# A change to a kernel

A Trainium2 kernel in raw Bass. Each change is traced through the code before it is run; then its result is given, and at the end why.

## The inputs

From the reference program:

~~~python
D_MODEL = 2048
BATCH = 1
SEQ = 512
DEPTH = 1
DEC_BATCH = 8
DEC_SEQ = 8
PAST_LEN = 2048
PAGE_SIZE = 128
ATT_HEADS = 16
ATT_HEAD_DIM = 64
D_ATT = ATT_HEADS * ATT_HEAD_DIM
Q_BLOCK = 128
D_SSM = D_MODEL
SSM_HEAD_DIM = 64
SSM_HEADS = D_SSM // SSM_HEAD_DIM
SSM_GROUPS = 8
SSM_STATE = 128
CONV_WIDTH = 4
CONV_DIM = D_SSM + 2 * SSM_GROUPS * SSM_STATE
SSD_CHUNK = 128
PEER_HEADS = 8
N_KEYS = 128
N_EXPERTS = N_KEYS * N_KEYS
PK_DIM = 256
PK_HALF = PK_DIM // 2
PK_TOPK = 16
PEER_BLOCK = 128
IN_SIZES = (D_ATT, D_ATT, D_ATT, ATT_HEADS, D_SSM, CONV_DIM, SSM_HEADS, D_MODEL, D_MODEL)
N_IN = 3 * D_ATT + ATT_HEADS + D_SSM + CONV_DIM + SSM_HEADS + 2 * D_MODEL
DEEPNORM_ALPHA = (2 * DEPTH) ** 0.25
DEEPNORM_BETA = (8 * DEPTH) ** -0.25
NORM_EPS = 1e-5
CACHE_FORGET_BIAS = 7.0
kernel_name = 'fox_mamba2_peer_hybrid_step'
~~~

The reference program's inputs, by name, type and shape:

~~~text
x_prompt: float32 [1, 512, 2048]
x_sample: float32 [8, 8, 2048]
cache_k: float32 [1, 160, 128, 16, 64]
cache_v: float32 [1, 160, 128, 16, 64]
cache_logf: float32 [1, 160, 128, 16]
state_ssm: float32 [1, 8, 32, 64, 128]
state_conv: float32 [1, 8, 3, 4096]
page_table: int32 [8, 16]
w_in: float32 [1, 2048, 13360]
b_fgate: float32 [1, 16]
conv_w: float32 [1, 4, 4096]
conv_b: float32 [1, 4096]
dt_bias: float32 [1, 32]
a_log: float32 [1, 32]
d_skip: float32 [1, 32]
ssm_norm_w: float32 [1, 2048]
w_br_att: float32 [1, 1024, 2048]
w_br_ssm: float32 [1, 2048, 2048]
w_out: float32 [1, 2048, 2048]
ln1_g: float32 [1, 2048]
ln1_b: float32 [1, 2048]
w_query: float32 [1, 2048, 2048]
sub_keys: float32 [1, 8, 2, 128, 128]
expert_u: float32 [1, 16384, 2048]
expert_v: float32 [1, 16384, 2048]
ln2_g: float32 [1, 2048]
ln2_b: float32 [1, 2048]
~~~

## The kernel

This version passes the check below. Parts that the changes do not touch are left out, as marked.

~~~python
from contextlib import ExitStack
import concourse.bass as bass
from concourse import mybir
F32 = mybir.dt.float32
F32R = mybir.dt.float32r
I32 = mybir.dt.int32
U32 = mybir.dt.uint32
ALU = mybir.AluOpType
ACT = mybir.ActivationFunctionType
AX = mybir.AxisListType.X
ds = bass.ds
P = 128
D = 2048
KT = D // P
TP, NB, TB = 512, 8, 8
TS = NB * TB
T = TP + TS
HALF = T // 2
AH, DH = 16, 64
DA = AH * DH
SH, SG, SR, SN = 32, 8, 4, 128
PAGES, PAGE = 16, 128
# ... lines 23 to 28 stand in the diff
MISC, Q0, K0, X0, B0, C0, Z0, GA0, GS0 = 0, 1, 9, 17, 33, 41, 49, 65, 81
NT = 97
TT = [(i * P, min(P, T - i * P)) for i in range(5)]
class Tools:
# ... lines 33 to 35 left out
    def pool_sem(self, name):
        return self.whole.enter_context(self.nc.semaphore(name))
    def sem(self, name):
        self.sems.append(self.ctx.enter_context(self.nc.semaphore(name)))
        return self.sems[-1]
# ... lines 41 to 45 left out
    def clear_last(self, pool):
        for s in self.last_sems:
            pool.sem_clear(s)
    def close(self):
        with self.nc.Block() as block:
            @block.gpsimd
            def _(pool):
# ... lines 53 to 64 left out
        sb = lambda n, s, d=F32: ctx.enter_context(nc.sbuf_tensor(n, s, d))
# ... lines 66 to 76 left out
def project_and_prompt(nc, tl, io, dr, early):
    RING = 4
# ... lines 79 to 92 left out
    with ExitStack() as ctx:
        sb = lambda n, s, d=F32: ctx.enter_context(nc.sbuf_tensor(n, s, d))
# ... lines 95 to 97 left out
        wh = sb("a_wh", [P, 2, KT * P], F32R)
        wl = sb("a_wl", [P, 2, KT * P], F32R)
        out = sb("a_out", [P, RING, T])
        vout = sb("a_vout", [P, 2, 5, 512])
        acc = ctx.enter_context(nc.psum_tensor("a_acc", [P, 8, 512], F32))
# ... lines 103 to 105 left out
        w_in = [tl.sem(f"a_w_in{s}") for s in range(RING)]
        wh_out = tl.sem("a_wh_out")
        w_split = tl.sem("a_w_split")
        item_done = tl.sem("a_item_done")
# ... lines 110 to 191 left out
        with nc.Block() as block:
            @block.sync
            def _(sp):
# ... lines 195 to 232 left out
                    sp.dma_start(w[:, it % RING, :], io["w_in"][ds(tile_of(r, t), 1)].rearrange("a p k n -> (a p) (k n)")
                                 ).then_inc(w_in[it % RING], 16)
# ... lines 235 to 243 left out
            def _(pe):
# ... lines 245 to 330 left out
            def _(act):
# ... lines 332 to 334 left out
                def split(it):
                    act.wait_ge(w_in[it % RING], 16 * (it // RING) + 16)
                    if it >= 2:
                        act.wait_ge(item_done, it - 1)
                    nc.scalar.copy(wh[:, it % 2, :], w[:, it % RING, :]).then_inc(wh_out, 1)
# ... lines 340 to 454 left out
            def _(dve):
# ... lines 456 to 459 left out
                def split(it, count):
                    dve.wait_ge(wh_out, count)
                    v.tensor_tensor(wl[:, it % 2, :], w[:, it % RING, :], wh[:, it % 2, :], ALU.subtract).then_inc(w_split, 1)
# ... lines 463 to 631 left out
            def _(pool):
# ... lines 633 to 689 left out
def mamba_and_samples(nc, tl, io, dr, early):
# ... lines 691 to 697 left out
    with ExitStack() as ctx:
        sb = lambda n, s, d=F32: ctx.enter_context(nc.sbuf_tensor(n, s, d))
# ... lines 700 to 738 left out
        st = sb("e_st", [P, 16])
# ... lines 740 to 757 left out
        y_out = tl.sem("c_y_out")
# ... lines 759 to 765 left out
        root_out = tl.sem("c_root_out")
# ... lines 767 to 793 left out
        with nc.Block() as block:
            @block.sync
            def _(sp):
# ... lines 797 to 801 left out
                def load_sums(g):
                    for i in range(SR):
                        row = dr["cs"][SR * g + i:SR * g + i + 1, :]
# ... lines 805 to 854 left out
            def _(pool):
# ... lines 856 to 882 left out
            def _(dve):
# ... lines 884 to 916 left out
                def after_matrix(g, c):
# ... lines 918 to 933 left out
                    elif c < 4:
                        for i in range(SR):
                            cols = slice(64 * i, 64 * i + 64)
                            v.scalar_tensor_tensor(hT[:, k, cols], hT[:, k, cols], cd[:, k, i, c:c + 1], p_s[:, cols], ALU.mult, ALU.add)
                    dve.drain().then_inc(h_out, 1)
                def sample_states(g, u):
                    k = g % 2
                    bank = (p_s, p_tok)[u % 2]
                    dve.wait_ge(u_out, 4 * g + u + 1)
                    for b in (2 * u, 2 * u + 1):
                        for i in range(SR):
                            cols = slice(64 * i, 64 * i + 64)
# ... lines 946 to 961 left out
                def normed(g):
# ... lines 963 to 1057 left out
            def _(act):
# ... lines 1059 to 1100 left out
            def _(pe):
# ... lines 1102 to 1139 left out
                def sample_states(g, u):
                    bank = (p_s, p_tok)[u % 2]
# ... lines 1142 to 1166 left out
                def scores(b, u):
# ... lines 1168 to 1172 left out
                    bank = e_ps[:, u, :]
# ... lines 1174 to 1184 left out
                    nc.tensor.matmul(bank, sel[:, b, :], rev[:, 512 * u:512 * u + 512], start=False, stop=True,
                                     skip_group_check=True).then_inc(s_out, 1)
# ... lines 1187 to 1250 left out
def front(nc, tl, io, dr, kept):
    NTL = D // P
    KA = DA // P
    W = KT * P
    RW = 3
    S = 2 * PH
    M1, M2, O1, Q1 = 0, NTL // 2, NTL // 2 + NTL, NTL // 2 + 3 * NTL
    ITEMS = Q1 + 2 * NTL
# ... lines 1259 to 1261 left out
    with ExitStack() as ctx:
        place = lambda c, n, s, d=F32: c.enter_context(nc.sbuf_tensor(n, s, d))
        sb = lambda n, s: place(ctx, n, s)
        def over(*named):
            with ExitStack() as c:
                return [place(c, *one) for one in named]
        (_, qt, sk, s1, tv, ti, tf, bv, bi, ba, bf, ex, ef, _, ei, gt, iota, _, xT) = over(
# ... lines 1269 to 1272 left out
            ("f_skip3", [P, 1176]), ("f_xT", [P, KT, 3 * P]))
        kept.qt, kept.sk, kept.ei, kept.gt, kept.iota, kept.xT = qt, sk, ei, gt, iota, xT
        xa, = over(("f_xa", [P, KA, T]))
        qo, = over(("f_qo", [P, 4, NX1]))
        mixH, = over(("f_mixH", [P, KT, T], F32R))
        xal = place(ctx, "f_xal", [P, KA, T], F32R)
        xah = place(ctx, "f_xah", [P, KA, T], F32R)
        xs, = over(("f_xs", [P, KT, T]))
        x1hA, = over(("f_x1hA", [P, KT, 2 * P], F32R))
        rr, x1T = over(("f_rr", [P, 5, D]), ("f_x1T", [P, KT, T]))
# ... lines 1283 to 1289 stand in the diff
        w, = over(("f_w", [P, RW, W]))
# ... lines 1291 to 1303 stand in the diff
        xl_out = tl.sem("f_xl_out")
# ... lines 1305 to 1310 stand in the diff
        gate_in = [tl.sem(f"f_gate_in{k}") for k in range(4)]
        gate_out = tl.sem("f_gate_out")
        mixed = tl.sem("f_mixed")
# ... lines 1314 to 1319 stand in the diff
        squares = tl.sem("f_squares")
        var_out = tl.sem("f_var_out")
        root_out = tl.sem("f_root_out")
        rstd_out = tl.sem("f_rstd_out")
        scaled = tl.sem("f_scaled")
        normed = tl.sem("f_normed")
# ... lines 1326 to 1330 left out
        q_stored = [tl.pool_sem(f"f_q_stored{k}") for k in range(4)]
        tok_stored = tl.pool_sem("f_tok_stored")
        turned_stored = [tl.pool_sem(f"f_turned_stored{j}") for j in range(5)]
        keys_in = tl.sem("f_keys_in")
        iota_in = tl.sem("f_iota_in")
        kept_in = tl.sem("f_kept_in")
# ... lines 1337 to 1339 left out
        def out_bank(g, c, i):
            return 2 * (c % 2) + i if g == 0 else ((4, 5, 0), (1, 2, 3))[c % 2][i]
# ... lines 1342 to 1345 left out
        SCORES_AT = (Q1 + NTL - 2, Q1 + NTL + 1)
        ROUTE_FROM = Q1 + NTL + 1
        TURN_AT.update({Q1 + 7 + u: [8 + 2 * u, 9 + 2 * u] for u in range(6)})
        with nc.Block() as block:
            @block.sync
            def _(sp):
                def load_item(i):
                    if i >= RW:
                        sp.wait_ge(item_done, i - RW + 1)
                    if i < M2:
                        src = io["w_ba"][2 * i:2 * i + 2].rearrange("a p k c -> p a (k c)")
                        dst = w[:, i % RW, :].rearrange("p (a n) -> p a n", a=2)
                    elif i < O1:
                        src, dst = io["w_bs"][i - M2].rearrange("p k c -> p (k c)"), w[:, i % RW, :]
                    elif i < Q1:
                        g, c, q = out_of(i)
                        src = io["w_out"][:, 4 * q:4 * q + 4, c * 512:c * 512 + 512]
                        dst = w[:, i % RW, :].rearrange("p (k n) -> p k n", n=512)
                    else:
                        src, dst = io["w_query"][(i - Q1) % NTL].rearrange("p k n -> p (k n)"), w[:, i % RW, :]
                    sp.dma_start(dst, src).then_inc(w_in[i % RW], 16)
                def load_gate(s):
                    if s >= 4:
                        sp.wait_ge(mixed, s - 3)
# ... lines 1370 to 1378 stand in the diff
                    load_gate(s)
                for q in range(4):
                    sp.dma_start(xs[:, 4 * q:4 * q + 4, :], dr["mT"][4 * q:4 * q + 4].rearrange("a p n -> p a n")).then_inc(xs_in[q], 16)
                load_item(2)
                sp.dma_start(ident[:, :], io["ident"]).then_inc(const_in, 16)
                for i in range(RW, ITEMS):
                    load_item(i)
# ... lines 1386 to 1390 left out
                    if i == Q1 + 4:
                        sp.wait_ge(item_done, Q1)
                        sp.dma_start(sk[:, :, :], io["keysT"]).then_inc(keys_in, 16)
                    if i == Q1 + NTL + 4:
                        sp.wait_ge(item_done, Q1 + NTL)
# ... lines 1396 to 1399 left out
                        sp.wait_ge(normed, 5)
                    if Q1 + NTL + 5 <= i < Q1 + NTL + 9:
                        ks = slice(4 * (i - Q1 - NTL - 5), 4 * (i - Q1 - NTL - 5) + 4)
# ... lines 1403 to 1410 stand in the diff
                            sp.dma_start(gb[:, b, :], io[name].to_broadcast([P, D])).then_inc(gb_in, 16)
            @block.tensor
            def _(pe):
# ... lines 1414 to 1432 left out
                def turn(m):
                    j, q = m // 4, m % 4
                    n = rows_of(j)
                    pe.wait_ge(normed, j + 1)
# ... lines 1437 to 1442 left out
                def out_piece(i):
                    g, c, q = out_of(i)
                    if g == 0 and c == 0:
                        pe.wait_ge(mixed, 2 * NTL - 2)
                        pe.wait_ge(mix_split, 4 * q + 4)
                    if q == 0:
                        before = unit(g, c - 2, len(GROUPS[g]) - 1) if c >= 2 else (-1, 5 + 2 * c)[g]
                        if before >= 0:
# ... lines 1451 to 1456 stand in the diff
                            a, b = wh[:, i % 2, kk * 512:kk * 512 + 512], wl[:, i % RW, kk * 512:kk * 512 + 512]
                            last = three(acc[0:n, out_bank(g, c, jj), :], ((hi, a), (hi, b), (lo, a)), k, 0, KT - 1)
                        if q == 3 and j != GROUPS[g][-1]:
                            last.then_inc(out_done, 1)
                    last.then_inc(item_done, 1)
                def query(i):
# ... lines 1463 to 1465 left out
                    if m < 2:
                        pe.wait_ge(summed, (17, 20)[m])
# ... lines 1468 to 1477 left out
                    last.then_inc(item_done, 1)
                def scores(half):
                    pe.wait_ge(q_out, 8 * half + 8)
                    if half == 0:
# ... lines 1482 to 1484 left out
                    for h in range(8):
                        last = nc.tensor.matmul(acc[:, 4 + h // 4, (h % 4) * NK:(h % 4 + 1) * NK], qt[:, 8 * half + h, :],
# ... lines 1487 to 1495 stand in the diff
                    elif i < Q1:
                        if i == O1:
# ... lines 1498 to 1506 left out
            def _(act):
                def split(i):
                    act.wait_ge(w_in[i % RW], 16 * (i // RW) + 16)
                    if i >= 2:
                        act.wait_ge(item_done, i - 1)
                    for h in range(2):
                        nc.scalar.copy(wh[:, i % 2, h * W // 2:(h + 1) * W // 2], w[:, i % RW, h * W // 2:(h + 1) * W // 2]).then_inc(wh_out, 1)
                def split_xa(q):
                    act.wait_ge(xa_in[q], 16)
                    nc.scalar.copy(xah[:, 2 * q:2 * q + 2, :], xa[:, 2 * q:2 * q + 2, :]).then_inc(xh_out, 1)
                def split_xs(q):
                    act.wait_ge(xs_in[q], 16)
                    nc.scalar.copy(xsh[:, 4 * q:4 * q + 4, :], xs[:, 4 * q:4 * q + 4, :]).then_inc(xh_out, 1)
# ... lines 1520 to 1541 left out
                def copy_turned(m):
# ... lines 1543 to 1545 left out
                    nc.scalar.copy(x1T[:, 4 * q:4 * q + 4, j * P:j * P + n],
                                   acc[:, 6 + m % 2, :].rearrange("p (a c) -> p a c", c=P)[:, :, 0:n]).then_inc(copied, 1)
                def x1_hi_first(half):
                    act.wait_ge(tok_stored, 32)
                    act.wait_ge(copied, 8)
                    nc.scalar.copy(x1h[0][:, 8 * half:8 * half + 8, :], x1T[:, 8 * half:8 * half + 8, 0:2 * P]).then_inc(x1h_out, 1)
                def x1_hi(j):
                    n = rows_of(j)
                    act.wait_ge(copied, 4 * j + 4)
                    nc.scalar.copy(x1h[1][:, :, (j - 2) * P:(j - 2) * P + n], x1T[:, :, j * P:j * P + n]).then_inc(x1h_out, 1)
                def copy_query(m):
                    lo, hi = COLS[m // NTL]
                    act.wait_ge(item_done, Q1 + m + 1)
# ... lines 1559 to 1562 left out
                    else:
                        if (m - NTL) % 8 == 0:
                            act.wait_ge(scored, (m - NTL) // 8 + 1)
                        nc.scalar.copy(qt[:, m - NTL, 0:TS], acc[:, m % 4, 2 * P:2 * P + TS])
                    nc.scalar.copy(qo[:, m % 4, 0:hi - lo], acc[:, m % 4, 0:hi - lo])
                    act.drain().then_inc(q_out, 1)
                def copy_scores(half):
# ... lines 1570 to 1580 stand in the diff
                        split(i + 1)
                    if i < M2:
                        sigmoid(2 * i)
# ... lines 1584 to 1586 left out
                    elif i < O1:
# ... lines 1588 to 1616 left out
            def _(dve):
                v = nc.vector
                halves = lambda x: x.rearrange("p (h c) -> p h c", h=2)
                def split(i):
                    for h in range(2):
                        dve.wait_ge(wh_out, 2 * i + h + 1)
                        part = slice(h * W // 2, (h + 1) * W // 2)
                        last = v.tensor_tensor(wl[:, i % RW, part], w[:, i % RW, part], wh[:, i % 2, part], ALU.subtract)
                    last.then_inc(w_split, 1)
                def split_xa(q):
                    dve.wait_ge(xh_out, q + 1)
                    k = slice(2 * q, 2 * q + 2)
                    v.tensor_tensor(xal[:, k, :], xa[:, k, :], xah[:, k, :], ALU.subtract).then_inc(xl_out, 1)
                def split_xs(q):
                    dve.wait_ge(xh_out, 4 + q + 1)
                    k = slice(4 * q, 4 * q + 4)
                    v.tensor_tensor(xsl[:, k, :], xs[:, k, :], xsh[:, k, :], ALU.subtract).then_inc(xl_out, 1)
                def mixing(s, i):
                    n = s % NTL
                    src = acc[:, 2 * (s % 4):2 * (s % 4) + 2, 0:HALF]
                    dve.wait_ge(gate_out, s + 1)
                    dve.wait_ge(item_done, i + 1)
                    if s < NTL:
                        v.tensor_tensor(halves(mixT[:, n, :]), src, halves(gate[:, s % 4, :]), ALU.mult).then_inc(mixed, 1)
                    else:
                        v.tensor_tensor(halves(t2[:, :]), src, halves(gate[:, s % 4, :]), ALU.mult)
                        dve.drain()
                        v.tensor_tensor(mixT[:, n, :], mixT[:, n, :], t2[:, :], ALU.add).then_inc(mixed, 1)
                        dve.drain()
                def mix_lo(n):
                    dve.wait_ge(mixh_out, n + 1)
                    v.tensor_tensor(mixL[:, n, :], mixT[:, n, :], mixH[:, n, :], ALU.subtract).then_inc(mix_split, 1)
                def add_residual(g, c, i, item):
                    j = GROUPS[g][i]
                    n = rows_of(j)
                    if j == GROUPS[g][-1]:
                        dve.wait_ge(item_done, item + 1)
                    else:
# ... lines 1655 to 1660 stand in the diff
                    n = rows_of(j)
                    dve.drain()
                    v.tensor_reduce(st[0:n, j, 4:5], st[0:n, j, 0:4], AX, ALU.add)
                    dve.drain()
                    v.tensor_scalar(st[0:n, j, 5:6], st[0:n, j, 4:5], -1.0 / D, None, ALU.mult).then_inc(mean_out, 1)
                def variance(j):
                    n = rows_of(j)
                    dve.wait_ge(squares, j + 1)
                    v.tensor_scalar(st[0:n, j, 7:8], st[0:n, j, 6:7], 1.0 / D, EPS, ALU.mult, ALU.add).then_inc(var_out, 1)
                def rstd(j):
                    n = rows_of(j)
                    dve.wait_ge(root_out, j + 1)
                    v.reciprocal(st[0:n, j, 9:10], st[0:n, j, 8:9])
                    dve.drain()
                    v.tensor_tensor(st[0:n, j, 10:11], st[0:n, j, 5:6], st[0:n, j, 9:10], ALU.mult).then_inc(rstd_out, 1)
# ... lines 1676 to 1680 left out
                def bias(j):
                    n = rows_of(j)
                    v.tensor_tensor(rr[0:n, j, :], rr[0:n, j, :], gb[0:n, 1, :], ALU.add).then_inc(normed, 1)
# ... lines 1684 to 1724 left out
                def route_first(piece):
# ... lines 1726 to 1728 left out
                    if piece < 6:
                        half, part = piece // 3, piece % 3
                        if part == 0:
                            dve.wait_ge(s_copied, half + 1)
# ... lines 1733 to 1744 left out
                    if piece == 9:
                        dve.wait_ge(item_done, Q1 + NTL)
                        dve.wait_ge(iota_in, 16)
                        v.tensor_tensor(gt[:, 0, :].rearrange("p (h k) -> p h k", h=PH), bv[:, :, :],
                                        bv[:, :, 0:1].to_broadcast([P, PH, TOPK]), ALU.subtract)
                    if 9 <= piece < 13:
                        numbers((piece - 9) // 2, (piece - 9) % 2)
# ... lines 1752 to 1761 stand in the diff
                        mixing(2 * i - 2, i - 1)
                        mixing(2 * i - 1, i - 1)
                    elif M2 < i <= O1:
                        mixing(NTL + i - 1 - M2, i - 1)
                    elif O1 < i <= Q1 and out_of(i - 1)[2] == 3:
                        g, c, _ = out_of(i - 1)
# ... lines 1768 to 1805 left out
            def _(pool):
                tl.clear_last(pool)
                def store_tile(j):
                    n = rows_of(j)
                    pool.wait_ge(normed, j + 1)
                    pool.dma_start(dr["x1"][j * P:j * P + n, :], rr[0:n, j, :]).then_inc(tok_stored, 16)
# ... lines 1812 to 1816 left out
                def store_query(m):
                    lo, hi = COLS[m // NTL]
                    pool.wait_ge(q_out, m + 1)
                    pool.dma_start(dr["qT"][m % NTL, :, lo:hi], qo[:, m % 4, 0:hi - lo]).then_inc(q_stored[m % 4], 16)
                pool.wait_ge(item_done, O1)
                for j in range(5):
                    n = rows_of(j)
                    pool.dma_start(rr[0:n, j, :], io["x_tok"][j * P:j * P + n, :]).then_inc(tok_in[j], 16)
# ... lines 1825 to 1828 left out
                for m in range(NTL):
                    store_query(m)
                    if m in (5, 7, 8):
# ... lines 1832 to 1839 stand in the diff
                for k in range(4):
# ... lines 1841 to 1847 stand in the diff
    DENSE = (1, 2)
    LATE = 3
    SLOT = {0: 0, 4: 1, LATE: 2}
    ND = 3 * P
# ... lines 1852 to 1857 left out
    SCORES_AT = {1: 0, 2: 3, 3: 6, 4: 11}
# ... lines 1859 to 1862 left out
    with ExitStack() as ctx:
        sb = lambda n, s, d=F32: ctx.enter_context(nc.sbuf_tensor(n, s, d))
        def over(*named):
            with ExitStack() as c:
                return [c.enter_context(nc.sbuf_tensor(n, sh, d)) for n, sh, d in named]
        hs = sb("i_hs", [P, 3, PICKS])
        cf = sb("i_cf", [P, 3, PICKS])
        junk = sb("i_junk", [P, 512])
        sb("i_qt_room", [P, S, P])
        _, s1 = over(("i_sk_room", [P, S, NK], F32), ("i_s1", [P, S, NK], F32))
# ... lines 1873 to 1876 left out
        tv, ti, tf, bv, bi, ba, bf, ex, ef = over(
            ("i_tv", [P, S, TOPK], F32), ("i_ti", [P, S, TOPK], U32), ("i_tf", [P, S, TOPK], F32), ("i_bv", [P, PH, TOPK], F32),
            ("i_bi", [P, PH, TOPK], U32), ("i_ba", [P, PH, TOPK], U32), ("i_bf", [P, 2, PH, TOPK], F32), ("i_ex", [P, 2, PICKS], F32),
            ("i_ef", [P, PICKS], F32))
# ... lines 1881 to 1886 stand in the diff
        sm = sb("i_sm", [P, 2, PH])
        tcol = sb("i_tcol", [P, 3])
        _, ho = over(("i_xT_room", [P, KT, ND], F32), ("i_ho", [P, 4, ND], F32))
        vh = sb("i_vh", [P, 2, D], F32R)
# ... lines 1891 to 1897 stand in the diff
        p_s, p_h = ps[:, 0:2, :], ps[:, 2:4, :]
        acc = ps[:, 4:8, :].rearrange("p a n -> p (a n)")
        rest = {0: x1[:, 0, :], 4: x1[:, 1, :], 3: x1[:, 0, :], 1: x1[:, 1, :], 2: qt.rearrange("p a b -> p (a b)")}
        sums = {0: acc, 4: acc, 3: sum3[:, :], 1: ps[:, 0:4, :].rearrange("p a n -> p (a n)"), 2: acc}
        const_in = tl.sem("i_const_in")
        gb_in = tl.sem("i_gb_in")
# ... lines 1904 to 1909 left out
        gates_out = tl.sem("i_gates_out")
        x1_in = [tl.sem(f"i_x1_in{k}") for k in range(2)]
        ut_in = [tl.sem(f"i_ut_in{k}") for k in range(RU)]
# ... lines 1913 to 1919 stand in the diff
        pick_in = [tl.pool_sem(f"i_pick_in{k}") for k in range(2)]
        u_dots = tl.sem("i_u_dots")
        gelu_out = tl.sem("i_gelu_out")
        moved = tl.pool_sem("i_moved")
# ... lines 1924 to 1940 left out
        root_out = tl.sem("i_root_out")
        normed = tl.sem("i_normed")
        y_out = tl.sem("i_y_out")
        rows_of = lambda j: TT[j][1]
        place = {j: p for p, j in enumerate(ORDER)}
        done = {j: p for p, j in enumerate(FIN)}
# ... lines 1947 to 1952 left out
        with nc.Block() as block:
            @block.sync
            def _(sp):
# ... lines 1956 to 1975 left out
                def store_y(j):
                    n, p = rows_of(j), done[j]
                    sp.wait_ge(normed, p + 1)
                    sp.dma_start(dr["y"][j * P:j * P + n, :], rest[j][0:n, :]).then_inc(y_out, 16)
                def tiles(lo, hi):
                    for e in range(max(8 * lo, RU), 8 * hi):
                        if e == NE - 6:
                            sp.wait_ge(routed, 4)
                            sp.wait_ge(placed, 16 * 2 * PICKS)
                            for m in range(4):
                                sp.wait_ge(h_stored[m], 16)
                            gate_tiles(0)
# ... lines 1988 to 1995 stand in the diff
                keys(3)
                tiles(SCORES_AT[2] + 1, SCORES_AT[3] + 1)
# ... lines 1998 to 2002 left out
                for i, name in enumerate(("ln2_g", "ln2_b")):
                    sp.dma_start(gb[:, i, :], io[name].to_broadcast([P, D])).then_inc(gb_in, 16)
# ... lines 2005 to 2007 left out
                sp.dma_start(qt[0:TS, :, :].rearrange("p a b -> p (a b)"), x1[TS:P, 1, :]).then_inc(hi_in, 16)
# ... lines 2009 to 2011 left out
                for e in range(4, NE):
# ... lines 2013 to 2017 left out
                    if e == 18:
                        sp.wait_ge(y_out, 16)
                        sp.dma_start(rest[LATE], dr["x1"][LATE * P:LATE * P + P, :]).then_inc(x1_in[0], 16)
                    if e == 22:
                        sp.wait_ge(joined, 1)
                        sp.dma_start(rest[2], dr["x1"][2 * P:3 * P, :]).then_inc(x1_last, 16)
                        store_y(4)
                    if e == 26:
                        sp.wait_ge(y_out, 32)
                        sp.dma_start(rest[1], dr["x1"][P:2 * P, :]).then_inc(x1_in[1], 16)
                for j in FIN[2:]:
                    store_y(j)
                sp.wait_ge(y_out, 80)
            @block.tensor
            def _(pe):
                pe.sem_inc(e_done, 4)
                def scores(p):
                    n = rows_of(ORDER[p])
                    if p > 1:
                        pe.wait_ge(q_in, 16 * p - 16)
                    for half in range(2):
                        if p > 1 or half:
                            pe.wait_ge(s_copied, 2 * p - 2 + half)
# ... lines 2041 to 2052 left out
                def dense_v(e):
# ... lines 2054 to 2060 left out
                    for i in range(2):
                        if e == 0 and i == 1:
                            pe.wait_ge(hi_out, 1)
                        cols = slice(i * P, i * P + P)
# ... lines 2065 to 2072 left out
                edges = [0] + [SCORES_AT[p] for p in range(1, 5)] + [16]
# ... lines 2074 to 2080 left out
            def _(act):
# ... lines 2082 to 2154 left out
                for e in range(NE):
# ... lines 2156 to 2173 left out
                    if e == 121:
                        square(LATE)
                    if e == 123:
                        root(LATE)
                for j in DENSE:
                    square(j)
                for j in DENSE:
                    root(j)
            @block.vector
            def _(dve):
                v = nc.vector
                dve.sem_inc(row_used, R)
                def top16(n, src, lo, hi, vals, idx):
                    for i in range(lo, hi):
                        v.max(vals[0:n, i, 0:8], src(i))
# ... lines 2189 to 2263 left out
                def residual(j, count):
                    if count:
                        dve.wait_ge(x1_in[place[j]], count)
                    v.tensor_copy(acc, rest[j])
# ... lines 2268 to 2282 stand in the diff
                    v.tensor_tensor(cf[:, SLOT[j], a:b], cf[:, SLOT[j], a:b], gt[:, j, a:b], ALU.mult)
                    dve.drain()
                def gate_mul(n):
                    dve.wait_ge(act_g, n + 1)
                    v.tensor_tensor(hb[:, n % 2, :, :], hb[:, n % 2, :, :], wb[:, n % 2, :, :], ALU.mult).then_inc(mul_out, 1)
                def gate_lo(n):
                    dve.wait_ge(gh_out, n + 1)
                    v.tensor_tensor(gl[:, n % 2, :, :], hb[:, n % 2, :, :], gh[:, n % 2, :, :], ALU.subtract).then_inc(gl_out, 1)
                def v_lo(e):
                    dve.wait_ge(vh_out, e + 1)
                    v.tensor_tensor(vl[:, e % 2, :], ut[:, (e + 2) % RV, :], vh[:, e % 2, :], ALU.subtract).then_inc(vl_out, 1)
                def mean(j):
                    n = rows_of(j)
                    dve.drain()
                    v.tensor_scalar(st[0:n, j, 1:2], st[0:n, j, 0:1], -1.0 / D, None, ALU.mult).then_inc(mean_out, 1)
                def finish(j):
                    n = rows_of(j)
# ... lines 2300 to 2307 stand in the diff
                        dve.wait_ge(tile_done, j)
                    more = {"accum_out": st[0:n, j, 0:1]} if j != 4 else {}
                    v.scalar_tensor_tensor(rr, rr, ALPHA, sums[j][0:n, :], ALU.mult, ALU.add, **more)
                    if j == 4:
                        v.tensor_copy(x1[TS:P, 1, :], acc[TS:P, :]).then_inc(hi_out, 1)
# ... lines 2313 to 2315 left out
                def join_halves():
                    rr = x1[0:TS, 1, :]
                    dve.wait_ge(hi_in, 16)
                    v.scalar_tensor_tensor(rr, rr, 1.0, qt[0:TS, :, :].rearrange("p a b -> p (a b)"), ALU.mult, ALU.add,
                                           accum_out=st[0:TS, 4, 0:1]).then_inc(joined, 1)
                    mean(4)
                def variance(j):
# ... lines 2323 to 2326 left out
                    v.tensor_scalar(st[0:n, j, 7:8], st[0:n, j, 6:7], 1.0 / D, EPS, ALU.mult, ALU.add).then_inc(var_out, 1)
                def norm(j, part):
                    n, p = rows_of(j), done[j]
                    rr = rest[j][0:n, :]
                    if part == 0:
                        dve.wait_ge(root_out, p + 1)
                        dve.wait_ge(gb_in, 32)
                        v.reciprocal(st[0:n, j, 9:10], st[0:n, j, 8:9])
                        dve.drain()
                        v.tensor_scalar(rr, rr, st[0:n, j, 1:2], st[0:n, j, 9:10], ALU.add, ALU.mult)
                    if part == 1:
                        v.tensor_tensor(rr, rr, gb[0:n, 0, :], ALU.mult)
                    if part == 2:
                        v.tensor_tensor(rr, rr, gb[0:n, 1, :], ALU.add)
                    dve.drain()
                    if part == 2:
                        dve.sem_inc(normed, 1)
                def sum_gates(i, h):
                    for k in range(TOPK * h, TOPK * h + TOPK):
                        q = k % 4 * PICKS
                        v.scalar_tensor_tensor(junk[:, q:q + PICKS], ed[:, i, :], ed[:, i, k:k + 1], gt[:, DENSE[i], :],
                                               ALU.is_equal, ALU.mult, accum_out=gd[:, i, k:k + 1])
                        if k % 4 == 3:
# ... lines 2350 to 2360 left out
                residual(0, 0)
                for c in range(16):
                    for k in range(8):
# ... lines 2364 to 2370 stand in the diff
                    hooks(c)
                dve.drain().then_inc(u_dots, 1)
                coefs(0, 0, PICKS, 1)
# ... lines 2374 to 2389 left out
                for e in range(NE):
# ... lines 2391 to 2415 left out
                    if e in (124, 125, 126):
                        norm(LATE, e - 124)
                for j in DENSE:
                    finish(j)
                for j in DENSE:
                    variance(j)
                for j in DENSE:
                    for part in range(3):
                        norm(j, part)
            @block.gpsimd
# ... lines 2426 to 2432 stand in the diff
                                            bass.IndirectOffsetOnAxis(hx[:, LATE, k:k + 1], axis=0)).then_inc(pick_in[k // UN % 2], 16)
                def scatter(s):
                    i, k = s // PICKS, s % PICKS
# ... lines 2436 to 2439 left out
                    pool.indirect_dma_start(w_flat, bass.IndirectOffsetOnAxis(hx[:, DENSE[i], k:k + 1], axis=0), gd[:, i, k:k + 1], None
                                            ).then_inc(placed, 16)
                def scatters_by(m):
                    return 0 if m < 144 else PICKS * (m - 143) // 88 if m < 232 else min(2 * PICKS, PICKS + m - 231)
# ... lines 2444 to 2452 stand in the diff
                pool.wait_ge(moved, 32)
                for k in range(HP):
                    gather(P + k, io["expert_u"], ei[:, 4, k:k + 1])
                    scatters(P + k)
                for k in range(PICKS):
                    gather(first_v[0] + k, io["expert_v"], ei[:, 0, k:k + 1])
# ... lines 2459 to 2479 left out
def build(nc, io, dr):
    dr = dict(dr)
# ... lines 2482 to 2484 left out
    tl = Tools(nc, whole)
# ... lines 2486 to 2489 left out
    kept = Kept()
# ... lines 2491 to 2494 left out
def kernel(**inputs):
# ... lines 2496 to 2505 left out
    w_in = a["w_in"][0]
# ... lines 2507 to 2512 left out
    conv_par = np.concatenate([a["conv_w"][0].T, a["conv_b"][0][:, None], a["state_conv"][0].transpose(2, 0, 1).reshape(4096, 3 * NB)],
                              axis=1).reshape(32, P, 5 + 3 * NB)
# ... lines 2515 to 2547 left out
        "w_ba": tiles(a["w_br_att"][0]), "w_bs": tiles(a["w_br_ssm"][0]),
# ... lines 2549 to 2558 left out
    io = {n: nc.dram_tensor("in_" + n, w.shape, mb.dt.from_np(w.dtype), kind="ExternalInput").ap() for n, w in arrays.items()}
    dr = {n: nc.dram_tensor("out_" + n, s, F32, kind="ExternalOutput").ap() for n, s in OUTS.items()}
# ... lines 2561 to 2564 left out
    kk = o["kT_out"].reshape(DA, T).T
# ... lines 2566 to 2575 left out
~~~

## The check

Each version is built for the chip and then run in the instruction-level simulator with its race detector on. The run must end, and the outputs must be finite and agree with the reference within bounds. A version can fail by a data race, a semaphore race, a deadlock, NaN or inf, wrong values, a read of memory that it has not written, or a refusal by the build. The simulator fills memory that was never written with NaN and refuses most reads of bytes that still belong to an earlier tile.

## Change 1, to the kernel above

~~~diff
--- before.py
+++ after.py
@@ -23,6 +23,9 @@
 PH, NK, TOPK = 8, 128, 16
 PICKS = PH * TOPK
 ALPHA = 2.0 ** 0.25
+ROWS = 8
+ROW_ORDER = (2, 4, 5, 6, 3, 7, 0, 1)
+AHEAD = 4
 EPS = 1e-5
 NEG = -1e30
 LOW = -3.0e38
@@ -1283,7 +1286,11 @@
         _, x1l = over(("f_rr_below", [P, 5, D]), ("f_x1l", [P, KT, T], F32R))
         xsl = place(ctx, "f_xsl", [P, KT, T], F32R)
         xsh = place(ctx, "f_xsh", [P, KT, T], F32R)
-        pad = sb("f_pad", [P, 5 * D - KT * T])
+        SHIFT = 680
+        pad = sb("f_pad", [P, 5 * D - KT * T + SHIFT])
+        _, kept.row = over(("f_row_room", [P, 3072]), ("i_row", [P, ROWS, D]))
+        kept.row_in = [tl.pool_sem(f"i_row_in{k}") for k in range(ROWS)]
+        ei_out = tl.sem("f_ei_out")
         mixT, = over(("f_mixT", [P, KT, T]))
         junkB, x1hB = over(("f_junkB", [P, KT, P]), ("f_x1hB", [P, KT, NX1], F32R))
         mixL = place(ctx, "f_mixL", [P, KT, T], F32R)
@@ -1291,13 +1298,17 @@
         wl = place(ctx, "f_wl", [P, RW, W], F32R)
         wh = place(ctx, "f_wh", [P, 2, W], F32R)
         gate, t2 = over(("f_gate", [P, 4, T]), ("f_t2", [P, T]))
-        _, kept.x1 = over(("f_skip4", [P, 680]), ("f_x1", [P, 2, D]))
+        kept.x1, = over(("f_x1", [P, 2, D]),)
         gb = sb("f_gb", [P, 2, D])
         st = sb("f_st", [P, 5, 12])
         ident = sb("f_ident", [P, P])
         acc = ctx.enter_context(nc.psum_tensor("f_acc", [P, 8, 512], F32))
         junk = (x1T[:, :, 2 * P:3 * P], junkB)
         x1h = (x1hA, x1hB)
+        _, mix_pair = over(("f_rr_under", [P, 5, D]), ("f_mix_pair", [P, KT, T], F32R))
+        mixS = mix_pair[:, :, T - P:T]
+        mixHf, = over(("f_mixH_bits", [P, KT, T]),)
+        t_low = pad[:, 5 * D - KT * T:5 * D - KT * T + 512]
         xa_in = [tl.sem(f"f_xa_in{q}") for q in range(4)]
         xs_in = [tl.sem(f"f_xs_in{q}") for q in range(4)]
         xh_out = tl.sem("f_xh_out")
@@ -1305,6 +1316,8 @@
         const_in = tl.sem("f_const_in")
         gb_in = tl.sem("f_gb_in")
         w_in = [tl.sem(f"f_w_in{s}") for s in range(RW)]
+        w0_in = tl.sem("f_w0_in")
+        w0_split = tl.sem("f_w0_split")
         wh_out = tl.sem("f_wh_out")
         w_split = tl.sem("f_w_split")
         item_done = tl.sem("f_item_done")
@@ -1314,6 +1327,7 @@
         mixh_out = tl.sem("f_mixh_out")
         mix_split = tl.sem("f_mix_split")
         tok_in = [tl.pool_sem(f"f_tok_in{j}") for j in range(5)]
+        pair_out = tl.sem("f_pair_out")
         out_done = tl.sem("f_out_done")
         summed = tl.sem("f_summed")
         mean_out = tl.sem("f_mean_out")
@@ -1370,9 +1384,11 @@
                     sp.dma_start(gate[:, s % 4, :], dr["uT"][(GA0 if s < NTL else GS0) + s % NTL]).then_inc(gate_in[s % 4], 16)
                 def load_xa(q):
                     sp.dma_start(xa[:, 2 * q:2 * q + 2, :], dr["attT"][2 * q:2 * q + 2].rearrange("a p n -> p a n")).then_inc(xa_in[q], 16)
+                sp.dma_start(w[:, 0, 0:W // 2], io["w_ba"][0].rearrange("p k c -> p (k c)")).then_inc(w0_in, 16)
                 load_xa(0)
-                load_item(0)
-                for q in range(1, 4):
+                load_xa(1)
+                sp.dma_start(w[:, 0, W // 2:W], io["w_ba"][1].rearrange("p k c -> p (k c)")).then_inc(w_in[0], 16)
+                for q in range(2, 4):
                     load_xa(q)
                 load_item(1)
                 for s in range(4):
@@ -1403,8 +1419,10 @@
                         sp.dma_start(xT[:, ks, :], dr["x1T"][ks, :, P:4 * P].rearrange("k p n -> p k n")).then_inc(kept_in, 16)
                     if i == Q1 + NTL + 9:
                         sp.dma_start(kept.x1[:, 0, :], dr["x1"][0:P, :]).then_inc(kept_in, 16)
+                        for half in range(2):
+                            sp.dma_start(kept.x1[half * TS:half * TS + TS, 1, :], dr["x1"][TP:T, :]).then_inc(kept_in, 16)
                     if i == ITEMS - 1:
-                        sp.wait_ge(kept_in, 80)
+                        sp.wait_ge(kept_in, 112)
                     if i == O1 + 3:
                         sp.wait_ge(mixed, 2 * NTL)
                         for b, name in enumerate(("ln1_g", "ln1_b")):
@@ -1451,6 +1469,21 @@
                             pe.wait_ge(summed, before + 1)
                     for jj, j in enumerate(GROUPS[g]):
                         n = rows_of(j)
+                        if n < P:
+                            if c == 0 and q == 0:
+                                pe.wait_ge(pair_out, 2)
+                            for kk in range(4):
+                                k = 4 * q + kk
+                                a, b = wh[:, i % 2, kk * 512:kk * 512 + 512], wl[:, i % RW, kk * 512:kk * 512 + 512]
+                                bank = out_bank(g, c, jj)
+                                if k == 0:
+                                    last = nc.tensor.matmul(acc[:, bank, :], mixS[:, k, :], a, start=True, stop=False, skip_group_check=True)
+                                last = nc.tensor.matmul(acc[0:n, bank, :], mixH[:, k, j * P:j * P + n], b, start=False, stop=False,
+                                                        skip_group_check=True)
+                                if k > 0:
+                                    last = nc.tensor.matmul(acc[:, bank, :], mixS[:, k, :], a, start=False, stop=(k == KT - 1),
+                                                            skip_group_check=True)
+                            continue
                         for kk in range(4):
                             k = 4 * q + kk
                             hi, lo = mixH[:, k, j * P:j * P + n], mixL[:, k, j * P:j * P + n]
@@ -1487,9 +1520,14 @@
                                                 sk[:, 8 * half + h, :], start=True, stop=True)
                     last.then_inc(scored, 1)
                 for i in range(ITEMS):
-                    pe.wait_ge(w_split, i + 1)
+                    if i == 0:
+                        pe.wait_ge(w0_split, 1)
+                    else:
+                        pe.wait_ge(w_split, i + 1)
                     if i < M2:
                         merge(2 * i, i, 0, KA, xah, xal)
+                        if i == 0:
+                            pe.wait_ge(w_split, 1)
                         merge(2 * i + 1, i, 1, KA, xah, xal).then_inc(item_done, 1)
                     elif i < O1:
                         merge(NTL + i - M2, i, 0, KT, xsh, xsl).then_inc(item_done, 1)
@@ -1570,11 +1608,21 @@
                     act.wait_ge(scored, half + 1)
                     nc.scalar.copy(s1[:, 8 * half:8 * half + 8, :].rearrange("p a b -> p (a b)"),
                                    acc[:, 4:6, :].rearrange("p a n -> p (a n)")).then_inc(s_copied, 1)
+                def pair(h):
+                    act.wait_ge(mix_split, NTL)
+                    src = (mixHf, mixT)[h]
+                    nc.scalar.copy(mixS[:, :, h * TS:h * TS + TS], src[:, :, TP:T]).then_inc(pair_out, 1)
+                act.wait_ge(w0_in, 16)
+                nc.scalar.copy(wh[:, 0, 0:W // 2], w[:, 0, 0:W // 2]).then_inc(wh_out, 1)
                 split_xa(0)
-                split(0)
-                for q in range(1, 4):
+                split_xa(1)
+                act.wait_ge(w_in[0], 16)
+                nc.scalar.copy(wh[:, 0, W // 2:W], w[:, 0, W // 2:W]).then_inc(wh_out, 1)
+                for q in range(2, 4):
                     split_xa(q)
                 for i in range(ITEMS):
+                    if O1 + 4 <= i < O1 + 6:
+                        pair(i - O1 - 4)
                     if Q1 < i:
                         copy_query(i - Q1 - 1)
                     if i + 1 < ITEMS:
@@ -1655,6 +1703,13 @@
                         dve.wait_ge(out_done, (c if g == 0 else 4 + 2 * c + i) + 1)
                     dve.wait_ge(tok_in[j], 16)
                     part = rr[0:n, j, c * 512:c * 512 + 512]
+                    if n < P:
+                        v.tensor_copy(t_low[0:n, :], acc[TS:P, out_bank(g, c, i), :])
+                        v.scalar_tensor_tensor(part, part, ALPHA, acc[0:n, out_bank(g, c, i), :], ALU.mult, ALU.add)
+                        dve.drain()
+                        v.scalar_tensor_tensor(part, part, 1.0, t_low[0:n, :], ALU.mult, ALU.add,
+                                               accum_out=st[0:n, j, c:c + 1]).then_inc(summed, 1)
+                        return
                     v.scalar_tensor_tensor(part, part, ALPHA, acc[0:n, out_bank(g, c, i), :], ALU.mult, ALU.add,
                                            accum_out=st[0:n, j, c:c + 1]).then_inc(summed, 1)
                 def mean(j):
@@ -1752,10 +1807,14 @@
                     if piece == 13:
                         v.scalar_tensor_tensor(ef[:, :], ex[:, 0, :], float(NK), ex[:, 1, :], ALU.mult, ALU.add)
                         dve.drain()
-                        v.tensor_copy(ei[:, 0, :], ef[:, :])
+                        v.tensor_copy(ei[:, 0, :], ef[:, :]).then_inc(ei_out, 1)
+                dve.wait_ge(wh_out, 1)
+                v.tensor_tensor(wl[:, 0, 0:W // 2], w[:, 0, 0:W // 2], wh[:, 0, 0:W // 2], ALU.subtract).then_inc(w0_split, 1)
                 split_xa(0)
-                split(0)
-                for q in range(1, 4):
+                split_xa(1)
+                dve.wait_ge(wh_out, 2)
+                v.tensor_tensor(wl[:, 0, W // 2:W], w[:, 0, W // 2:W], wh[:, 0, W // 2:W], ALU.subtract).then_inc(w_split, 1)
+                for q in range(2, 4):
                     split_xa(q)
                 for i in range(ITEMS):
                     if 0 < i <= M2:
@@ -1832,8 +1891,19 @@
                         store_tile((2, 3, 4)[(5, 7, 8).index(m)])
                     if m in (9, 11, 13):
                         store_turned((2, 3, 4)[(9, 11, 13).index(m)])
+                def row_ahead(m, item):
+                    pool.wait_ge(ei_out, 1)
+                    pool.wait_ge(item_done, item + 1)
+                    pool.indirect_dma_start(kept.row[:, ROW_ORDER[m], :], None, io["expert_u"],
+                                            bass.IndirectOffsetOnAxis(ei[:, 0, m:m + 1], axis=0)).then_inc(kept.row_in[m], 16)
                 for m in range(NTL, 2 * NTL):
                     store_query(m)
+                    if m == 2 * NTL - 3:
+                        row_ahead(0, ITEMS - 3)
+                        row_ahead(1, ITEMS - 3)
+                    if m == 2 * NTL - 2:
+                        row_ahead(2, ITEMS - 2)
+                        row_ahead(3, ITEMS - 2)
                 pool.wait_ge(tok_stored, 80)
                 for j in range(5):
                     pool.wait_ge(turned_stored[j], 16)
@@ -1841,7 +1911,7 @@
                     pool.wait_ge(q_stored[k], 16 * 8)
 def peer(nc, tl, io, dr, kept):
     S = 2 * PH
-    R = 8
+    R = ROWS
     UN = 16
     ORDER = (0, 4, 1, 2, 3)
     FIN = (0, 4, 3, 1, 2)
@@ -1881,6 +1951,7 @@
         sum3 = sb("i_sum3", [P, D])
         sb("i_kept_room", [P, 10 * PICKS + TOPK])
         qt, sk, ei, gt, iota, xT, x1 = kept.qt, kept.sk, kept.ei, kept.gt, kept.iota, kept.xT, kept.x1
+        row, row_in = kept.row, kept.row_in
         hx = sb("i_hx", [P, 5, PICKS], I32)
         ed = sb("i_ed", [P, 2, PICKS])
         gd = sb("i_gd", [P, 2, PICKS])
@@ -1891,7 +1962,7 @@
         vl = sb("i_vl", [P, 2, D], F32R)
         ut = sb("i_ut", [P, RU, KT * P])
         gb = ut[:, RU - 2:RU, :]
-        row = sb("i_row", [P, R, D])
+        sb("i_row_room", [P, R, D])
         sb("i_x1_room", [P, 2, D])
         st = sb("i_st", [P, 5, 10])
         ps = ctx.enter_context(nc.psum_tensor("i_ps", [P, 8, 512], F32))
@@ -1913,7 +1984,6 @@
         e_done = tl.sem("i_e_done")
         h_out = tl.sem("i_h_out")
         h_stored = [tl.sem(f"i_h_stored{k}") for k in range(4)]
-        row_in = [tl.pool_sem(f"i_row_in{k}") for k in range(R)]
         row_used = tl.sem("i_row_used")
         placed = tl.pool_sem("i_placed")
         gates_summed = tl.sem("i_gates_summed")
@@ -1988,8 +2058,6 @@
                             gate_tiles(1)
                         sp.wait_ge(e_done, e - RU + 1 + 4)
                         sp.dma_start(ut[:, e % RU, :], io["u_tiles"][e].rearrange("p k n -> p (k n)")).then_inc(ut_in[e % RU], 16)
-                for half in range(2):
-                    sp.dma_start(x1[half * TS:half * TS + TS, 1, :], dr["x1"][TP:T, :]).then_inc(x1_in[1], 16)
                 tiles(0, SCORES_AT[1] + 1)
                 keys(2)
                 tiles(SCORES_AT[1] + 1, SCORES_AT[2] + 1)
@@ -2268,15 +2336,15 @@
                     dve.drain()
                 def dot(j, k, m):
                     dve.wait_ge(row_in[m % R], 16 * (m // R + 1))
-                    v.tensor_tensor_reduce(row[:, m % R, :], row[:, m % R, :], acc, 1.0, 0.0, ALU.mult, ALU.add,
+                    v.tensor_tensor_reduce(row[:, ROW_ORDER[m % R], :], row[:, ROW_ORDER[m % R], :], acc, 1.0, 0.0, ALU.mult, ALU.add,
                                            hs[:, SLOT[j], k:k + 1]).then_inc(row_used, 1)
                 def add(j, k):
                     m = first_v[j] + k
                     dve.wait_ge(row_in[m % R], 16 * (m // R + 1))
                     if k == 0:
-                        v.tensor_scalar(sums[j], row[:, m % R, :], cf[:, SLOT[j], 0:1], None, ALU.mult).then_inc(row_used, 1)
+                        v.tensor_scalar(sums[j], row[:, ROW_ORDER[m % R], :], cf[:, SLOT[j], 0:1], None, ALU.mult).then_inc(row_used, 1)
                     else:
-                        v.scalar_tensor_tensor(sums[j], row[:, m % R, :], cf[:, SLOT[j], k:k + 1], sums[j], ALU.mult, ALU.add).then_inc(row_used, 1)
+                        v.scalar_tensor_tensor(sums[j], row[:, ROW_ORDER[m % R], :], cf[:, SLOT[j], k:k + 1], sums[j], ALU.mult, ALU.add).then_inc(row_used, 1)
                     dve.drain()
                 def coefs(j, a, b, count):
                     dve.wait_ge(gelu_out, count)
@@ -2300,8 +2368,8 @@
                     rr = rest[j][0:n, :]
                     if j == LATE:
                         dve.wait_ge(x1_in[0], 16)
-                    if j in (4, 1):
-                        dve.wait_ge(x1_in[1], 32 if j == 4 else 48)
+                    if j == 1:
+                        dve.wait_ge(x1_in[1], 16)
                     if j == 2:
                         dve.wait_ge(x1_last, 16)
                     if j in DENSE:
@@ -2364,7 +2432,7 @@
                         dot(0, 8 * c + k, 8 * c + k)
                     hooks(c)
                 dve.drain().then_inc(u_dots, 1)
-                residual(4, 32)
+                residual(4, 0)
                 for c in range(16, 24):
                     for k in range(8):
                         dot(4, 8 * (c - 16) + k, 8 * c + k)
@@ -2426,7 +2494,7 @@
             def _(pool):
                 def gather(m, table, index):
                     pool.wait_ge(row_used, m + 1)
-                    pool.indirect_dma_start(row[:, m % R, :], None, table, bass.IndirectOffsetOnAxis(index, axis=0)
+                    pool.indirect_dma_start(row[:, ROW_ORDER[m % R], :], None, table, bass.IndirectOffsetOnAxis(index, axis=0)
                                             ).then_inc(row_in[m % R], 16)
                 def pick(k):
                     pool.indirect_dma_start(hs[:, SLOT[LATE], k:k + 1], None, h_flat,
@@ -2444,9 +2512,10 @@
                 def scatters(m):
                     for s in range(scatters_by(m - 1), scatters_by(m)):
                         scatter(s)
-                tl.clear_last(pool)
-                for k in range(PICKS):
+                for k in range(AHEAD, PICKS):
                     gather(k, io["expert_u"], ei[:, 0, k:k + 1])
+                    if k == R - 1:
+                        tl.clear_last(pool)
                 pool.wait_ge(gates_out, 2)
                 pool.dma_start(ei[TS:P, 4, 0:HP], ei[0:TS, 4, HP:PICKS]).then_inc(moved, 16)
                 pool.dma_start(gt[TS:P, 4, 0:HP], gt[0:TS, 4, HP:PICKS]).then_inc(moved, 16)
~~~

### Trace

1. Hunks in order.
   - Constants: `ROWS`, `ROW_ORDER`, `AHEAD`.
   - `front` SBUF: `pad` grows by 680 words. `kept.row` is placed behind a 3072-word skip. `kept.row_in` and `ei_out` are added.
   - `kept.x1` loses its 680-word skip.
   - After `ident`, three new views: `mix_pair`/`mixS`, `mixHf`, and `t_low` in `pad`.
   - Semaphores `w0_in`, `w0_split`, `pair_out`.
   - SP: item 0 is loaded in two halves, and the `kept.x1` half loads move here (`kept_in` 80 to 112).
   - PE: a branch for the 64-row tile in `out_piece`, and split waits for item 0.
   - ACT: `pair`, and item 0 in halves.
   - DVE: a branch in `add_residual`, `ei_out`, and item 0 in halves.
   - Pool: `row_ahead` for four gathers.
   - `peer`: rows go through `ROW_ORDER`, `row_in` comes from `kept`, x1 waits change, gathers start at 4, and `clear_last` moves.

2. Item 0 halves. `W//2` is 1024 words, and `w_ba[0]` gives KA*P = 8*128 = 1024 words. The first half raises `w0_in` to 16, the second raises `w_in[0]` to 16. Item 3 waits `16 * (3 // 3) + 16` = 32 and item 3 adds the second 16, so the count holds. `wh_out` receives two increments for item 0, as `split(1)` expects in `2 * i + h + 1` = 3. PE waits `w0_split` 1, then `w_split` 1 before the odd tile. Item 1 waits `w_split` 2. These counts agree.

3. Layout of `front`, in words, counting from the base of its context. `over` enters tensors in an inner ExitStack and leaves it, so its space is free again. `place(ctx, ...)` and `sb` stay live. T = 512 + 64 = 576.
   - `xal` 8*576 = 4608, `xah` 4608: top 9216.
   - `xsl` 9216, `xsh` 9216: top 27648.
   - `pad` 10240 - 9216 + 680 = 1704: top 29352.
   - `mixL` 9216: 38568. `wl` 6144: 44712. `wh` 4096: 48808.
   - `gb` 4096: 52904. `st` 60: 52964. `ident` 128: 53092.
   That is 212368 bytes per partition. With 224 KiB active less 16 KiB of DMA scratch, the Trainium skill's SBUF page gives about 208 KiB, 212992 bytes, so 624 bytes remain if nothing else is live before this context. The persistent set fits narrowly.

4. Does `kept.x1` keep its address? Before, it was at 28672 + 19456 + 680 = 48808. Now it is at 29352 + 19456 = 48808. It is unchanged, and it now overlays `gb` exactly (4096 words) and neither `st` nor `ident`. The loads into it come after `sp.wait_ge(normed, 5)`, by which `bias` has read `gb` for the last tile.

5. Row slots. `kept.row` begins at 29352 + 3072 = 32424 and is 16384 long, ending at 48808, which is where x1 begins. Slot 2 is offset 7168 to 9216 behind `pad`. `x1hB` ends at 2048 + 16*320 = 7168 if `NX1` is 320, the width of tiles 2 to 4 (its definition is unseen). Slot 4 is `w`/`wl` slot 1, slot 5 is slot 2, slot 6 is `wh[0]`. ITEMS = 56 + 32 = 88. `row_ahead(1, 85)` waits `item_done` 86; item 85 uses w slot 85 % 3 = 1 and no later item does. `row_ahead(2, 86)` waits 87; item 86 used slot 2 and `wh[0]`, and item 87 uses slot 0 and `wh[1]`. All four destinations are free.

6. The new views. The lines
   `_, mix_pair = over(("f_rr_under", [P, 5, D]), ("f_mix_pair", [P, KT, T], F32R))`
   and `mixHf, = over(("f_mixH_bits", [P, KT, T]),)` stand after `ident`, `acc`, `junk` and `x1h`. Their names imply addresses under `rr` (9216 + 10240 = 19456, as `x1l`) and at `mixH` (0). Does `over` give those addresses? It gives whatever is free at the moment of the call. `rr` and `x1l` received theirs because they were requested when only `xal` and `xah` were live. At this call everything in step 3 is live.

7. Can the request be served at all? `f_rr_under` needs 10240 words and `f_mix_pair` 9216, both live inside the inner ExitStack, 19456 words or 77824 bytes. Added to 212368 this is 290192 bytes per partition. That exceeds 212992, the 229376 active bytes, and even the 262144-byte address stride. Freed `over` regions supply no hole, since later `place` calls have filled them. No printed line closes a stack before this call: `xal`, `xah`, `xsl`, `xsh`, `mixL`, `wl`, `wh` all go through `place(ctx, ...)`.

8. `mixHf` afterwards needs 36864 bytes, and 212368 + 36864 = 249232, which is also beyond the active size. Even if it were granted, it would lie at word 53092 rather than on `mixH`, and `pair(0)` would copy bytes nobody wrote. That is a second consequence of the same placement.

9. Remaining places, assuming intended addresses. `mixS` holds hi tails in columns 0 to 63 and lo tails in 64 to 127. `mixT` shares bytes with `mixL`, as both start right behind `pad`, and `mix_split` 16 orders the read. PE sums mixS*a into 128 rows and hi*b into rows 0 to 63. The group's first matmul has `start=True` over all 128 rows, so both partition halves are cleared. `add_residual` copies `acc[TS:P]` into `t_low`, drains, then adds, giving hi*a + hi*b + lo*a. `t_low` is pad words 1024 to 1535 of 1704, past the end of `x1T` at 28672.

10. `peer` counts. `kept_in` was 5*16 = 80, and two more DMAs give 112. `x1_in[1]` loses 32, so 48 becomes 16 and `residual(4, 0)` needs no wait. `gather(4)` waits `row_used` 5 against an initial 8. `row_in[0..3]` got their first 16 from `row_ahead`, and gather 8 brings 32, matching `16 * (m // R + 1)`.

11. Weighing. Semaphore counts, row slots and arithmetic hold as intended. The fault is allocation: two views are requested after all persistent tensors, and the first needs about 75 KiB over the usable space. It is met while the kernel is being built, before any instruction runs, and does not depend on schedule. The forecast is a refusal for lack of SBUF space at `f_rr_under`/`f_mix_pair`. The one reservation is that the allocator itself is not printed.

Verdict before the run: the build refuses it (chance of passing: 7 in 100).

### Result

The version was refused by the build.

~~~text
AssertionError: ran out of SBUF while allocating tensor f_rr_under (dt.float32[128, 5, 2048]); need 40960B, have 448B (base=228896, top=229344)
  line 47, in run: stage(self.nc, self, *args)
  line 1308, in front: _, mix_pair = over(("f_rr_under", [P, 5, D]), ("f_mix_pair", [P, KT, T], F32R))
  line 1270, in over: return [place(c, *one) for one in named]
  line 1266, in <lambda>: place = lambda c, n, s, d=F32: c.enter_context(nc.sbuf_tensor(n, s, d))
~~~

## Trying a fix

Steps 6 and 7 found it: `f_rr_under` asks for 40960 bytes with 448 left below 229344. Both aliases must be requested at their targets' stack tops: `mix_pair` beside `x1l`, before `xsl`; `mixHf` beside `mixH`, before `xal`, which also mends step 8.

~~~diff
--- before.py
+++ after.py
@@ -1279,4 +1279,5 @@
         qo, = over(("f_qo", [P, 4, NX1]))
         mixH, = over(("f_mixH", [P, KT, T], F32R))
+        mixHf, = over(("f_mixH_bits", [P, KT, T]),)
         xal = place(ctx, "f_xal", [P, KA, T], F32R)
         xah = place(ctx, "f_xah", [P, KA, T], F32R)
@@ -1285,4 +1286,5 @@
         rr, x1T = over(("f_rr", [P, 5, D]), ("f_x1T", [P, KT, T]))
         _, x1l = over(("f_rr_below", [P, 5, D]), ("f_x1l", [P, KT, T], F32R))
+        _, mix_pair = over(("f_rr_under", [P, 5, D]), ("f_mix_pair", [P, KT, T], F32R))
         xsl = place(ctx, "f_xsl", [P, KT, T], F32R)
         xsh = place(ctx, "f_xsh", [P, KT, T], F32R)
@@ -1306,7 +1308,5 @@
         junk = (x1T[:, :, 2 * P:3 * P], junkB)
         x1h = (x1hA, x1hB)
-        _, mix_pair = over(("f_rr_under", [P, 5, D]), ("f_mix_pair", [P, KT, T], F32R))
         mixS = mix_pair[:, :, T - P:T]
-        mixHf, = over(("f_mixH_bits", [P, KT, T]),)
         t_low = pad[:, 5 * D - KT * T:5 * D - KT * T + 512]
         xa_in = [tl.sem(f"f_xa_in{q}") for q in range(4)]
~~~

The views now repeat the requests for `x1l` and `mixH` at the same stack tops, so they fit and alias words 19456 and 0. Persistent space is unchanged. `mixS` lies beyond `rr`, over `xsh`, whose readers finished before `pair`, and over words of `pad` that `t_low` does not use. The main risk is a race that the refusal hid: the early loads of `dr["x1"][TP:T]` likely rest on a left-out wait for the store. That leaves a pass likely, not certain. Chance of passing: 82 in 100.

The patched version read memory that it had not written, or went out of bounds.

~~~text
RuntimeError: Attempt to read data for sbuf tensor f_mixH_bits (id: 100) accessed memory that's potentially conflicting with
  - f_mixH (line 1266, 
~~~

### A second try, on top of the first

The first fault is gone: the build passes and the views fit, but it hid this fault. The message, cut after "(line 1266, ", refuses a read of `f_mixH_bits` because its bytes conflict with `f_mixH`. `pair(0)` reads `mixHf`, added by the change and never written; `mixH` holds the values at that address. `pair(1)` has the same slip: `mixT` and `mixL` both start behind `pad`. `mix_lo(n)` reads `mixT` and writes `mixL`, and `pair` waits for `mix_split` at `NTL`, so by then the bytes belong to `mixL`. The repair must read each half through the tensor that wrote it: `mixH`, then `mixL`. The subtraction in `mix_lo` already reads `mixH` as F32R. Mending `pair` leaves addresses and counts alone, and `mixHf` then has no printed use.

~~~diff
--- before.py
+++ after.py
@@ -1279,5 +1279,4 @@
         qo, = over(("f_qo", [P, 4, NX1]))
         mixH, = over(("f_mixH", [P, KT, T], F32R))
-        mixHf, = over(("f_mixH_bits", [P, KT, T]),)
         xal = place(ctx, "f_xal", [P, KA, T], F32R)
         xah = place(ctx, "f_xah", [P, KA, T], F32R)
@@ -1611,5 +1610,5 @@
                 def pair(h):
                     act.wait_ge(mix_split, NTL)
-                    src = (mixHf, mixT)[h]
+                    src = (mixH, mixL)[h]
                     nc.scalar.copy(mixS[:, :, h * TS:h * TS + TS], src[:, :, TP:T]).then_inc(pair_out, 1)
                 act.wait_ge(w0_in, 16)
~~~

Both copies now read tensors that own their bytes, ordered by `mix_split`. The values are already in F32R form, so copying them into `mixS` should keep the products. New risk: a ScalarE copy with an F32R source is not printed elsewhere, and a refusal is possible. `mixS` also shares bytes with `x1T`, but its columns 448 to 575 stay apart from those written early. The unseen store wait remains, so a pass is likely but open. Chance of passing: 80 in 100.

The patched version passed the check.

The run confirms that the patched version passes the check; it was not run on a chip. Moving `mix_pair` cures the refusal, and of the change only the view `mixHf` is given up. The second try's edit of `pair` reads the same addresses under the same wait as the first try did, now through `mixH` and `mixL` and as F32R. It satisfies the check's rule on owners, and the printed code shows no fault in those reads that a chip would have met. In the first try, "Both aliases must be requested" is false for `mixHf`: `pair` can read `mixH` itself. No run tested the `mixL` half alone. The wait for the early loads was guessed from left-out lines. `mix_pair` could stand anywhere from behind `xah` to before `xsl`.

## Why change 1 failed

The deciding rule comes from `over`, which leaves its inner `ExitStack` at once: the tensors live at the line of the call fix a view's room and address. `x1T` and `x1l` fit because, of the tensors counted in step 3, only `xal` and `xah` were live at their calls.

The second rule is the check's: bytes belong to the tensor that last wrote them. In the check, an equal address gives another tensor no right to most reads, even after a wait.

On a chip. The build refuses this version, so no program exists and nothing reaches a chip.

The trace in hindsight. The forecast of a refusal was right. Steps 6 and 7 decided it: the late `over` call finds every persistent tensor live.

The sum of 212368 in step 3 is consistent with the message: 228896 - 212368 = 16528, that is 16384 of scratch, as the Trainium skill's SBUF page has it, and 144 more that the printed code does not explain. Step 3's 624 spare bytes assumed that nothing else was live. Those 144 bytes, and a top that lies 32 bytes under 229376, bring it to the real figure, 448. Step 11's doubt about the unprinted allocator is settled.

Steps 8 and 9 stopped short of the second fault. Step 8 saw the danger of a wrong address for `mixHf`, but the first try gave it the right one and its read was still refused. Step 9 found that `mixT` shares bytes with `mixL` and asked only whether `mix_split` orders the read, not which tensor owns the bytes by then.

Step 5 assumed that `NX1` is 320; its definition is left out. The patched version leaves the counts of steps 2 and 10 alone, and it passed the check.

To carry over. When a change adds an overlay view through a helper that allocates and frees at once, add up what is live at the line of the call: that sum and the room that the call itself asks for fix both whether the view fits and which address it gets, whatever its name suggests. Then ask which tensor last wrote the bytes, and read them through that one.
